# A change to a kernel

A Trainium2 kernel in raw Bass. Each change is traced through the code before it is run; then its result is given, and at the end why.

## The inputs

From the reference program:

~~~python
D_MODEL = 1024
BATCH = 1
SEQ = 256
DEPTH = 2
CHUNK = 64
N_MIXERS = 2
N_A_LAYERS = (DEPTH + 1) // 2
N_B_LAYERS = DEPTH // 2
EPS = 1e-6
RET_HEADS = 4
RET_QK_DIM = D_MODEL // RET_HEADS
RET_V_DIM = 2 * RET_QK_DIM
RET_V_WIDTH = RET_HEADS * RET_V_DIM
RET_IN_WIDTH = 2 * D_MODEL + 2 * RET_V_WIDTH
ROPE_BASE = 10000.0
SGU_BLOCK = 128
SGU_GROUPS = 8
SGU_FFN = 6 * D_MODEL
SGU_HALF = SGU_FFN // 2
SGU_GROUP_DIM = SGU_HALF // SGU_GROUPS
PEER_HEADS = 8
PEER_NKEYS = 128
PEER_EXPERTS = PEER_NKEYS * PEER_NKEYS
PEER_KEY_DIM = 256
PEER_HALF = PEER_KEY_DIM // 2
PEER_TOPK = 16
PEER_TOKEN_BLOCK = 128
DEPTH_2 = 1
MEM_LEN = 256
ATT_WIDTH = D_MODEL // 2
HEAD_DIM = 64
N_ATT_HEADS = ATT_WIDTH // HEAD_DIM
CONV_WIDTH = D_MODEL - ATT_WIDTH
CONV_K = 3
DILATED_PATTERNS = ((128, 1), (512, 4), (2048, 16))
N_MEM_HEADS = 4
MEM_HEAD_DIM = D_MODEL // N_MEM_HEADS
D_FF = 4 * D_MODEL
NORM_EPS = 1e-6
NEG_INF = -1e30
IN_COLS = 3 * ATT_WIDTH + 3 * CONV_WIDTH
def setup_inputs(seed=0):
    out = dict(first_inputs(seed))
    for name, value in second_inputs(seed + 1).items():
        if name != "x":
            out[name + "_2"] = value
    return out
def setup_inputs(seed=0):
    import zlib
    import numpy as np
    out = dict(_drawn_inputs(seed))
    spreads = {}
    factors = {'sgu_b_in': 4.619,
     'sgu_ln_g': 4.043,
     'sgu_ln_b': 7.774,
     'g_mix_2': 3.757,
     'g_attn_out_2': 8.0,
     'g_conv_out_2': 8.0,
     'g_xattn_2': 8.0,
     'g_mem_2': 8.0,
     'g_mlp_2': 4.993,
     'g_final_2': 2.736}
    for name, (base, spread) in spreads.items():
        noise = np.random.default_rng([zlib.crc32(name.encode()), seed]).standard_normal(out[name].shape)
        drawn = base * np.exp(spread * noise) if base else spread * noise
        out[name] = __import__('jax').numpy.asarray(drawn.astype(out[name].dtype))
    for name, factor in factors.items():
        out[name] = (out[name] * factor).astype(out[name].dtype)
    return out
~~~

## The kernel

This version passes the check below. Parts that the changes do not touch are left out, as marked.

~~~python
import collections
from contextlib import ExitStack
import numpy as np
import concourse.bass as bass
from concourse import mybir
F32 = mybir.dt.float32
F32R = mybir.dt.float32r
BF16 = mybir.dt.bfloat16
I32 = mybir.dt.int32
U32 = mybir.dt.uint32
ALU = mybir.AluOpType
ACT = mybir.ActivationFunctionType
AX_X = mybir.AxisListType.X
P = 128
D = 1024
S = 256
TT = S // P
KD = D // P
EPS = 1e-6
CHUNK = 64
RET_HEADS = 4
RET_QK = D // RET_HEADS
ROPE_BASE = 10000.0
HALF = 3072
CU = HALF // P
# ... lines 26 to 37 left out
R = 4
RH = 4
BN = 512
BK = 4
# ... lines 42 to 45 left out
LEAD = 7
ATT_PAIRS = 4
# ... lines 48 to 56 stand in the diff
MEM_AT = (63, 69)
# ... lines 58 to 66 left out
ALL = [(t, g) for t in range(TT) for g in range(2)]
# ... lines 68 to 82 left out
    at, before, held = [], [], {}
# ... lines 84 to 101 left out
    place, before, held = [], [], {}
# ... lines 103 to 123 left out
def small_in_order():
# ... lines 125 to 129 left out
    for l in range(2):
        hT = turned(1 + 2 * l)
# ... lines 132 to 146 left out
def two_blocks(nc, w, out):
    MATS = matrices(w)
    blocks, first_block_of = [], {}
    for name, ap, kt, ns in MATS:
        inner = len(ns) if name == ("w_out",) else 1
        for n in ns:
            first_block_of[name + (n,)] = len(blocks) + (n if inner > 1 else ns.index(n) * (kt // BK))
        places = [(n, kb) for n in ns for kb in k_order(name, kt)]
        for n, kb in sorted(places, key=lambda place: place[1]) if inner > 1 else places:
            blocks.append(ap[n, kb].rearrange("p (k n) -> p k n", k=BK))
    SUM = sums_in_order()
    SMALL = small_in_order()
    def block_of(mat, n, step):
        return first_block_of[mat + (n,)] + step * (2 if mat == ("w_out",) else 1)
    ends_sum, mat_ends = {}, {}
    for (name, _, kt, ns) in MATS:
        for n in ns:
            label = name + (n - 6 if name == ("sgu_v",) else n,)
            last = block_of(name, n, kt // BK - 1)
            ends_sum[last] = ("kv", n + 1) if name == ("mem_kv",) else ("sum", SUM[label] + 1)
# ... lines 167 to 169 left out
    query_first = [first_block_of[("query", l, 0)] for l in range(2)]
    paired = {i for l in range(2) for i in range(query_first[l] + 4, query_first[l] + 10)} | set(range(kv_first, kv_first + 10))
    high_at = [i % 2 if i in paired else i % RH for i in range(limit)]
    early = {query_first[l] + 4 + e: R + e for l in range(2) for e in range(2)}
    raw_at, in_ring = [], 0
    for i in range(limit):
        raw_at.append(early[i] if i in early else in_ring % R)
        in_ring += i not in early
    raw_before = [max((j for j in range(i) if raw_at[j] == raw_at[i]), default=None) for i in range(limit)]
    raw_count = [sum(raw_at[j] == raw_at[i] for j in range(i + 1)) for i in range(limit)]
# ... lines 180 to 183 left out
    ADA_AT, ADA_BEFORE = ada_places()
    with ExitStack() as ctx:
        def sb(name, shape, dt=F32):
            return ctx.enter_context(nc.sbuf_tensor(name, shape, dt))
        def sem(name):
            return ctx.enter_context(nc.semaphore(name))
# ... lines 190 to 198 left out
        ring_high = sb("ring_high", [P, RH, BK, BN], F32R)
# ... lines 200 to 216 left out
        def at(name, offset, *shape, dt=F32):
            assert offset + int(np.prod(shape)) <= ARENA, name
            return nc.alloc_sbuf_tensor_at(name, [P, *shape], dt, offset=arena_base + 4 * offset)[:]
        hT_high, hT_low = at("hT_high", 0, KD, S, dt=F32R), at("hT_low", 2048, KD, S, dt=F32R)
        hT = (hT_high, hT_low)
# ... lines 222 to 234 left out
        raws = [ring[:, i] for i in range(R)] + early_raw
        raw_lows = [ring_low[:, i] for i in range(R)] + early_low
        p_s, p_qT, p_keysT = at("p_s", 4096, 4, TT, 512), at("p_qT", 18432, 2, 4, S), at("p_keysT", 20480, 16, P)
        arena_rows = [at(f"uv{i}", 8192 + 2048 * i, 2, D) for i in range(6)]
        high_rows = [nc.alloc_sbuf_tensor_at(f"uv_high{i}", [P, 2, D], F32, offset=high_base + 8192 * (2 + i))[:] for i in range(2)]
# ... lines 240 to 245 stand in the diff
        p_ij, p_ijf, p_eq = at("p_ij", 23168, 2, TOPK, dt=U32), at("p_ijf", 23200, 2, TOPK), at("p_eq", 23232, 2, 256)
# ... lines 247 to 277 left out
        pair = [ctx.enter_context(nc.psum_tensor(f"pair{i}", [P, 2, 512], F32)) for i in range(3)]
        small = [ctx.enter_context(nc.psum_tensor(f"small{i}", [P, 512], F32)) for i in range(2)]
        w_in = [sem(f"w_in{i}") for i in range(R + 2)]
        w_high, w_low, w_low_pool = sem("w_high"), sem("w_low"), sem("w_low_pool")
        t_high = sem("t_high")
        w_used = sem("w_used")
        sum_ready = sem("sum_ready")
        sum_taken = [sem(f"sum_taken{i}") for i in range(3)]
        small_ready = sem("small_ready")
        small_taken = [sem(f"small_taken{i}") for i in range(2)]
        x_in, c_in, cst_in, bias_in = sem("x_in"), sem("c_in"), sem("cst_in"), sem("bias_in")
# ... lines 289 to 295 stand in the diff
        first_in = [sem(f"first_in{k}") for k in range(KD)]
# ... lines 297 to 304 left out
        keys_in = sem("keys_in")
# ... lines 306 to 312 stand in the diff
        sgu_in, ws_in, ws_zero, ln_in = sem("sgu_in"), sem("ws_in"), sem("ws_zero"), sem("ln_in")
# ... lines 314 to 324 left out
        def own(eng, step):
            count, pending = [0], {}
            def did(ins, signal=step, value=None):
                if signal is step:
                    count[0] += 1
                    value = count[0]
                ins.then_inc(signal, 1)
                pending[signal.name] = (signal, value)
            def settle():
                for signal, value in pending.values():
                    eng.wait_ge(signal, value)
                pending.clear()
            return did, settle
        def wait_block_free(eng, old):
            if old in ends_sum:
                which, value = ends_sum[old]
                eng.wait_ge(kv_ready if which == "kv" else sum_ready, value)
            else:
                eng.wait_ge(w_used, old + 1 - sum(e <= old for e in ends_sum))
        def block_after(mat, n):
            return min(mat_ends[mat + (n,)][0] + 2, limit - 1)
        def taken_sum(name):
            i = SUM[name]
            return sum_taken[i % 3], i // 3 + 1
        def taken_small(name):
            i = SMALL[name]
            return small_taken[i % 2], i // 2 + 1
        def sum_of(name):
            return pair[SUM[name] % 3]
        def small_of(name):
            return small[SMALL[name] % 2]
        kv_pair = (SUM[("peer", 1, 1)] + 1) % 3
        landed = {}
        loads = [0] * ROW_SLOTS
        for l in range(2):
            for s in range(TT * PICKS):
# ... lines 361 to 383 left out
        def load_ada(eng, j):
# ... lines 385 to 391 left out
            if ADA_AT[j] == ("arena", 17920) and old is None:
                eng.wait_ge(scores_ready, RET_HEADS)
# ... lines 394 to 401 left out
        def half(g):
            return slice(g * 512, (g + 1) * 512)
# ... lines 404 to 409 stand in the diff
        def _(sp):
# ... lines 411 to 416 left out
            for i in range(limit):
                if raw_before[i] is not None:
                    wait_block_free(sp, raw_before[i])
                if i in early:
                    l = query_first.index(i - 4 - early[i] + R)
                    if early[i] == R:
                        sp.wait_ge(sum_ready, SUM[("sgu_out", 1) if l else ("ret_out", 1)] + 1)
# ... lines 424 to 427 left out
                sp.dma_start(raws[raw_at[i]], blocks[i]).then_inc(w_in[raw_at[i]], 16)
# ... lines 429 to 437 left out
        def _(pool):
            def load_gain(dst, row, signal):
                pool.dma_start(dst, bc(row.rearrange("(a d) -> a d", a=1), [P, D])).then_inc(signal, 16)
            def gathers(l):
                for s in range(TT * PICKS):
# ... lines 443 to 446 left out
                    if s == OPEN_AT:
                        pool.wait_ge(small_ready, SMALL[("scores", l, 3, TT - 1)] + 1)
# ... lines 449 to 465 left out
            def lows(blocks_here):
                for i in blocks_here:
                    pool.wait_ge(w_high, i + 1)
                    nc.gpsimd.tensor_tensor(raw_lows[raw_at[i]], raws[raw_at[i]], ring_high[:, high_at[i]].bitcast(F32), ALU.subtract)\
                        .then_inc(w_low_pool, 1)
            def convolution():
# ... lines 472 to 481 left out
                pool.wait_ge(*taken_sum(("w_in", 3)))
# ... lines 483 to 523 left out
            pool.wait_ge(h_ready, h_count(7, 1, 1))
            load_gain(out_gain, w["g_final_2"], gain_in[1])
        @block.tensor
        def _(pe):
            def open_sum(name):
                i = SUM[name]
                if i >= 3:
                    pe.wait_ge(sum_taken[i % 3], i // 3)
            def open_small(name):
                i = SMALL[name]
                if i >= 2:
                    pe.wait_ge(small_taken[i % 2], i // 2)
            def split(i):
                if i in low_by_pool:
                    pe.wait_ge(w_low_pool, low_by_pool.index(i) + 1)
                else:
                    pe.wait_ge(w_low, low_by_dve.index(i) + 1)
                return ring_high[:, high_at[i]], raw_lows[raw_at[i]]
            def tile_of(lhs, k, t):
                return lhs[:, t, k, :] if len(lhs.shape) == 4 else lhs[:, k, t * P:(t + 1) * P]
            def tile_product(acc, mat, n, step, kb, lhs, t, first, last):
                high, low = split(block_of(mat, n, step))
                for k in range(BK):
                    kk = kb * BK + k
# ... lines 548 to 552 left out
            def rows_product(name, mat, n, lhs, kt, before=None, apart=0):
# ... lines 554 to 558 left out
                for step in range(len(order) - apart):
# ... lines 560 to 563 left out
                    mm.then_inc(sum_ready if step == end else w_used, 1)
                for t in range(TT if apart else 0):
                    for step in range(len(order) - apart, len(order)):
# ... lines 567 to 569 left out
                        if t == TT - 1:
                            mm.then_inc(sum_ready if step == end else w_used, 1)
                    if t == 0:
                        mm.then_inc(half_ready, 1)
            def columns_product(name, mat, n, rhs, kt=KD, before=None, parts=None, during=None, tiles=range(4)):
                parts = range(kt // BK) if parts is None else parts
                if 0 in parts and 0 in tiles:
                    open_sum(name)
                acc = sum_of(name)
                for kb in parts:
                    if before:
                        before(kb)
                    i = first_block_of[mat + (n,)] + kb
                    high, low = split(i)
                    for nt in tiles:
                        if during and kb == parts[0]:
                            during(nt)
                        for k in range(BK):
                            kk = kb * BK + k
                            n_tile = slice(nt * P, (nt + 1) * P)
                            for j, (a, b) in enumerate(((high, rhs[0]), (high, rhs[1]), (low, rhs[0]))):
                                mm = nc.tensor.matmul(acc[:, nt // 2, nt % 2 * S:(nt % 2 + 1) * S], a[:, k, n_tile], b[:, kk, :],
                                                      start=(kk == 0 and nt % 2 == 0 and j == 0), stop=(kk == kt - 1 and j == 2),
                                                      skip_group_check=True)
                    if tiles[-1] == 3:
                        mm.then_inc(sum_ready if kb == kt // BK - 1 else w_used, 1)
# ... lines 596 to 638 left out
            def keep_warm(name, count):
                open_sum(name)
                for _ in range(count):
                    nc.tensor.matmul(sum_of(name)[:, 0, :].rearrange("p (a b) -> p a b", b=P), ident[:],
                                     ones[:].unsqueeze(1).broadcast_to([P, 4, P]), start=True, stop=True)
# ... lines 644 to 651 left out
            def turn_rows(n, h, tiles=range(TT)):
                if TT - 1 in tiles:
                    keep_running(("hT", n, tiles[0], 0), FILL.get(n, 0))
                for t in tiles:
                    for g in range(2):
                        turn_group(n, h, t, g)
# ... lines 658 to 681 left out
            def retention():
# ... lines 683 to 689 left out
                for h in range(RET_HEADS):
                    name = ("ret_s", h)
                    pe.wait_ge(*taken_sum(("ret_in", h // 2)))
                    pe.wait_ge(*taken_sum(("ret_in", 2 + h // 2)))
# ... lines 694 to 701 left out
                    mm.then_inc(small_ready, 1)
                for h in range(RET_HEADS):
# ... lines 704 to 707 left out
                    pe.wait_ge(*taken_sum(("ret_in", 4 + h)))
# ... lines 709 to 713 left out
                    nc.tensor.matmul(acc[:, 1, :], r_sT[:, h, S:S + P], vh[:, 1, :], start=False, stop=True)\
                        .then_inc(sum_ready, 1)
                    if h == RET_HEADS - 2:
                        keep_running(("ygT", 0), 5)
                def turn_head(h):
                    pe.wait_ge(yg_ready, h + 1)
                    for b in (2 * h, 2 * h + 1):
# ... lines 721 to 725 left out
                        mm.then_inc(small_ready, 1)
                def next_head(kb):
                    if kb + 1 < RET_HEADS:
                        turn_head(kb + 1)
                    for b in (2 * kb, 2 * kb + 1):
                        pe.wait_ge(*taken_small(("ygT", b)))
                turn_head(0)
                rows_product(("ret_out", 0), ("ret_out",), 0, r_ygT, 16, next_head)
                rows_product(("ret_out", 1), ("ret_out",), 1, r_ygT, 16, lambda kb: sum_mod(6) if kb == 0 else None, apart=2)
# ... lines 735 to 779 stand in the diff
                    for t in range(TT):
                        name = ("scores", l, c, t)
                        open_small(name)
                        for q in range(4):
# ... lines 784 to 800 stand in the diff
                            scores(c)
                    if s == TAKE_AT[3] + 4:
                        sum_mod(7 + 4 * l)
                    if l == 1 and s in MEM_AT:
                        turn_rows(6, m_h, (MEM_AT.index(s),))
# ... lines 806 to 816 left out
                            first_tile(5, ("w_in", 2), ("w_in",), 2, step)
# ... lines 818 to 820 left out
                for i in range(UNITS):
# ... lines 822 to 840 left out
                    if h == PEER_HEADS - 1:
                        pe.wait_ge(uv_used, (l * TT + t + 1) * PICKS)
                        pe.sem_inc(sum_ready, 1)
            def memory_block(c, kb):
                if c == 0 and kb == 0:
                    wait_hT(6)
                    last = max(i for i in SUM.values() if i < SUM[("peer", 1, 0)] and i % 3 == kv_pair)
                    pe.wait_ge(sum_taken[kv_pair], last // 3 + 1)
                if c and kb == 0:
                    pe.wait_ge(kv_taken, c)
                acc = pair[kv_pair]
                high, low = split(first_block_of[("mem_kv", c)] + kb)
                for k in range(BK):
                    kk = kb * BK + k
                    if c < 2:
                        for nt in range(4):
                            n_tile = slice(nt * P, (nt + 1) * P)
                            for j, (a, b) in enumerate(((high, hT[0]), (high, hT[1]), (low, hT[0]))):
                                mm = nc.tensor.matmul(acc[:, nt // 2, nt % 2 * S:(nt % 2 + 1) * S], a[:, k, n_tile], b[:, kk, :],
                                                      start=(kk == 0 and nt % 2 == 0 and j == 0), stop=(kk == KD - 1 and j == 2),
                                                      skip_group_check=True)
# ... lines 862 to 867 left out
                mm.then_inc(kv_ready if kb == 1 else w_used, 1)
            def sgu():
# ... lines 870 to 880 left out
                def mix(b):
# ... lines 882 to 889 left out
                    mm.then_inc(small_ready, 1)
# ... lines 891 to 907 left out
                second_tile(5, ("w_in", 2), ("w_in",), 2)
# ... lines 909 to 990 left out
                def scores(h):
                    name = ("matt", h)
                    open_sum(name)
                    acc = sum_of(name)
                    for t in range(TT):
                        for e in range(2):
                            mm = nc.tensor.matmul(acc[:, t, 0:S], n_qT[:, 2 * h + e, t * P:(t + 1) * P],
                                                  m_kT[:, 2 * h + e, :], start=(e == 0), stop=(e == 1))
                    mm.then_inc(sum_ready, 1)
# ... lines 1000 to 1060 left out
        def _(dve):
# ... lines 1062 to 1065 left out
            def lows(upto):
                while split_blocks[0] <= upto:
                    i = split_blocks[0]
                    if i not in low_by_pool:
                        dve.wait_ge(w_high, i + 1)
                        did(V.tensor_tensor(raw_lows[raw_at[i]], raws[raw_at[i]], ring_high[:, high_at[i]].bitcast(F32), ALU.subtract),
                            w_low, low_by_dve.index(i) + 1)
                    split_blocks[0] += 1
            lowered = [0]
            def low_of(dst, high, full, name=None, signal=(dve_step, None)):
                lowered[0] += 1
                dve.wait_ge(t_high, lowered[0])
                did(V.tensor_tensor(dst, full, high.bitcast(F32), ALU.subtract), *(taken_small(name) if name else signal))
            def lows_hT(n, groups=ALL):
                for t, g in groups:
                    name = ("hT", n, t, g)
                    place = (slice(None), slice(4 * g, 4 * g + 4), slice(t * P, (t + 1) * P))
                    low_of(hT_low[place], hT_high[place], small_of(name)[:, :].rearrange("p (k t) -> p k t", t=P), name)
            ada_done = [0]
            def adas(count):
                for j in range(ada_done[0], ada_done[0] + count):
                    v, k = 2 + j // KD, j % KD
                    rows = ada_rows[ADA_AT[j]]
# ... lines 1089 to 1093 left out
                    if k == KD - 1 and v > 2:
                        dve.wait_ge(small_ready, SMALL[("mod", v - 1, 1)] + 1)
# ... lines 1096 to 1103 left out
            def scale_row(v):
                scaled[0] += 1
                dve.wait_ge(mod_gain_in, 16 * scaled[0])
                for half in range(2):
                    name, part = ("mod", v, half), slice(half * 512, (half + 1) * 512)
                    dve.wait_ge(small_ready, SMALL[name] + 1)
# ... lines 1110 to 1113 left out
            def norm(n, src, dst, scale, shift=None, shift_mod=None, begun=False):
# ... lines 1115 to 1129 left out
                for t, g in ALL:
# ... lines 1131 to 1133 left out
                    else:
                        ins = V.scalar_tensor_tensor(out=dst[:, t, half(g)], in0=dst[:, t, half(g)], scalar=rstd[:, t:t + 1], in1=shift[:, half(g)],
# ... lines 1136 to 1143 stand in the diff
                for g in range(2):
# ... lines 1145 to 1149 left out
            def wait_tile(name, t):
                if t == 0:
                    dve.wait_ge(half_ready, {("ret_out", 1): 1, ("sgu_out", 1): 2, ("down", 1): 3}[name])
                else:
                    dve.wait_ge(sum_ready, SUM[name] + 1)
            def last_product_and_norm(n, name, tmp, gate, h, scale, shift, shift_mod):
                wait_mod(dve, shift_mod)
                for t in range(TT):
                    wait_tile(name, t)
                    xc = x[:, t, 512:D]
                    did(V.tensor_tensor(tmp[:, t, :], sum_of(name)[:, t, :], gate[:, 512:D], ALU.mult),
                        *(taken_sum(name) if t else (dve_step, None)))
                    settle()
                    did(V.tensor_tensor(xc, xc, tmp[:, t, :], ALU.add))
                    settle()
# ... lines 1165 to 1173 stand in the diff
                    xc = x[:, t, half(g)]
                    did(V.tensor_tensor(xc, xc, sum_of(name)[:, t, :], ALU.add), *(taken_sum(name) if t else (dve_step, None)))
# ... lines 1176 to 1182 left out
            def add_product(name, c, tmp, gate=None):
                dve.wait_ge(sum_ready, SUM[name] + 1)
# ... lines 1185 to 1194 left out
            def first_modulations():
# ... lines 1196 to 1198 left out
                for k in range(KD):
                    rows, before = [first_rows[i].rearrange("p a d -> p (a d)") for i in (k, k - 1)]
# ... lines 1201 to 1212 left out
                for v in range(2):
                    rows = first_rows[KD - 1][:, 1 - v, :]
# ... lines 1215 to 1324 left out
            def choose(l, i, step):
# ... lines 1326 to 1329 left out
                rows = [p_s[:, h // 2, t, h % 2 * 256 + p * P:h % 2 * 256 + (p + 1) * P] for p in range(2)]
# ... lines 1331 to 1382 left out
                    chose(V.tensor_tensor(p_idx[:, h * TOPK:(h + 1) * TOPK], p_ef, p_i[:, 1, :], ALU.add), idx_ready, unit + 1)
# ... lines 1384 to 1390 stand in the diff
                    sq = [P, h8, width]
                    picks = slice(part * h8, (part + 1) * h8)
# ... lines 1393 to 1408 left out
                dve.wait_ge(first_scores, l + 1)
# ... lines 1410 to 1420 left out
                chose_before()
# ... lines 1422 to 1428 stand in the diff
                rows_of(1, TOPK, idx_ready, l * UNITS + 1)
# ... lines 1430 to 1435 left out
            def dot(l, s):
                dve.wait_ge(*landed[l, s])
                n = l * TT * PICKS + s
                u = uv_rows[SLOT[l][s]][:, 0, :]
# ... lines 1440 to 1449 stand in the diff
                    if l == 0 and i == WS_UNIT - 1:
                        dve.wait_ge(ws_in, 16)
                        did(V.memset(s_wsT[CHUNK:P, :, 0:CHUNK], 0.0), ws_zero, 1)
                    for k in range(TOPK):
# ... lines 1454 to 1459 left out
                            choose(l, i + 1, k + LEAD)
# ... lines 1461 to 1468 stand in the diff
                        if l == 1 and s == MEM_NORM_AT + 2:
                            norm(6, m_h, m_h, m_row_gain, begun=True)
                        if l == 1 and s - 3 in MEM_AT:
                            t = MEM_AT.index(s - 3)
# ... lines 1473 to 1805 left out
        def _(act):
# ... lines 1807 to 1809 left out
            def highs(upto):
                while split_blocks[0] <= upto:
                    i = split_blocks[0]
                    if high_before[i] is not None:
                        wait_block_free(act, high_before[i])
                    act.wait_ge(w_in[raw_at[i]], 16 * raw_count[i])
                    did(A.activation(ring_high[:, high_at[i]], raws[raw_at[i]], ACT.Copy), w_high, i + 1)
                    split_blocks[0] += 1
            raised = [0]
            def high_of(dst, full):
                raised[0] += 1
                did(A.activation(dst, full, ACT.Copy), t_high, raised[0])
# ... lines 1822 to 1865 left out
            def final_tile_root(t):
# ... lines 1867 to 1869 left out
                did(A.activation(root[:, one], ms[:, one], ACT.Sqrt, scale=1.0 / D, bias=eps[:, 0:1]), final_root, t + 1)
            def take_hT(n, groups=ALL):
                for t, g in groups:
                    name = ("hT", n, t, g)
# ... lines 1874 to 1879 stand in the diff
            def take_sum(name, dst, func=ACT.Copy):
                act.wait_ge(sum_ready, SUM[name] + 1)
                did(A.activation(dst, sum_of(name)[:, :, :], func), *taken_sum(name))
# ... lines 1883 to 1888 left out
            def retention():
# ... lines 1890 to 1907 left out
                def yg_high(h):
                    for b in (2 * h, 2 * h + 1):
                        act.wait_ge(small_ready, SMALL[("ygT", b)] + 1)
                        high_of(r_ygT[0][:, 2 * b:2 * b + 2, :].rearrange("p f t -> p (f t)"), small_of(("ygT", b))[:, :])
                for h in range(RET_HEADS):
                    act.wait_ge(sum_ready, SUM[("ret_y", h)] + 1)
# ... lines 1914 to 1924 left out
                    did(A.activation(hs[:, 4:6], hs[:, 2:4], ACT.Sqrt), y_root, h + 1)
                    if h:
# ... lines 1927 to 1944 stand in the diff
                def take_query(c):
                    take_sum(("query", l, c), columns(p_qT[:, c % 2]))
# ... lines 1947 to 1963 stand in the diff
                        act.wait_ge(kv_ready, c + 1)
                        dst = columns(m_kT[:, 4 * c:4 * c + 4, :]) if c < 2 else m_v[:, :, (c - 2) * 512:(c - 1) * 512]
                        did(A.activation(dst, pair[kv_pair][:, :, :], ACT.Copy), kv_taken, c + 1)
                    for k in range(TOPK):
# ... lines 1968 to 1979 left out
                        did(A.activation(p_diag[:, n % DIAGS, :], ident[:], ACT.Copy, scale=p_w[:, d:d + 1]), diag_ready, n + 1)
# ... lines 1981 to 1995 stand in the diff
                        if l == 1 and k == 10 and KV_UNIT <= i < KV_UNIT + 8:
                            highs(kv_first + i - KV_UNIT + 2)
                        if l == 1 and s - 2 in MEM_AT:
                            t = MEM_AT.index(s - 2)
# ... lines 2000 to 2014 left out
            def sgu():
# ... lines 2016 to 2021 left out
                for c in range(6):
# ... lines 2023 to 2026 left out
                    act.wait_ge(sum_ready, SUM[name] + 1)
# ... lines 2028 to 2037 left out
                for b in range(CU // 2):
                    if b and b % 2 == 0:
                        highs(first_block_of[("sgu_out", 0)] + b // 2 + 1)
                    act.wait_ge(us_ready, b + 1)
                    high_of(s_us[0][:, 2 * b:2 * b + 2, :], s_t[:, 4 + 2 * (b % 2):6 + 2 * (b % 2), :])
# ... lines 2043 to 2055 stand in the diff
                    stat = b_stat[:, b % 2]
                    for t in range(TT):
# ... lines 2058 to 2097 left out
                for t in range(TT):
                    act.wait_ge(small_ready, SMALL[("att_rows", t)] + 1)
# ... lines 2100 to 2244 left out
~~~

## The check

Each version is built for the chip and then run in the instruction-level simulator with its race detector on. The run must end, and the outputs must be finite and agree with the reference within bounds. A version can fail by a data race, a semaphore race, a deadlock, NaN or inf, wrong values, a read of memory that it has not written, or a refusal by the build. The simulator fills memory that was never written with NaN and refuses most reads of bytes that still belong to an earlier tile.

## Change 1, to the kernel above

~~~diff
--- before.py
+++ after.py
@@ -48,9 +48,10 @@
 WS_UNIT = 6
 OPEN_AT = 68
 KV_UNIT = 4
-PIECES = (2, 6, 10, 14, 18, 22, 26, 30, 33, 36, 39, 42, 45, 48, 51, 54)
-TAKE_AT = {2: 32, 3: 56}
-HIGH_AT = (0, 5, 17, 32, 44, 57)
+PIECES = (0, 1, 2, 3) + tuple(range(8, 56, 3))
+TAKE_AT = {1: 5, 2: 31, 3: 55}
+HIGH_AT = {20: 6, 32: 7, 44: 8, 56: 9}
+LOW_AT = {0: 3, 5: 4, 12: 5, 21: 6, 33: 7, 45: 8, 57: 9}
 EXIT_AT = 170
 ROOT_AT = 184
 TURN_AT = 200
@@ -240,6 +241,7 @@
         uv_rows = arena_rows + high_rows + [spare[:]]
         p_h = nc.alloc_sbuf_tensor_at("p_h", [P, TT, D], F32, offset=gain_base)[:]
         p_tmp = at("p_tmp", 5120, D)
+        p_hT = at("p_hT", 17408, KD, P)
         p_row, p_top, p_pos = at("p_row", 22528, 2, NKEYS), at("p_top", 22784, 2, TOPK), at("p_pos", 22816, 2, TOPK, dt=U32)
         p_posf = at("p_posf", 22848, 2, TOPK)
         p_cand, p_best, p_at = at("p_cand", 22880, TOPK, TOPK), at("p_best", 23136, TOPK), at("p_at", 23152, TOPK, dt=U32)
@@ -289,7 +291,7 @@
         rope_in, decay_in = sem("rope_in"), sem("decay_in")
         gain_in = [sem("gain_in0"), sem("gain_in1")]
         mix_gain_in, half_ready, x_half = sem("mix_gain_in"), sem("half_ready"), sem("x_half")
-        head_ready, head_taken = sem("head_ready"), sem("head_taken")
+        head_ready, head_taken, query_head = sem("head_ready"), sem("head_taken"), sem("query_head")
         final_rows, final_sq, final_ms, final_root = sem("final_rows"), sem("final_sq"), sem("final_ms"), sem("final_root")
         c_ready, ones_ready = sem("c_ready"), sem("ones_ready")
         x_ready, root_ready, h_ready = sem("x_ready"), sem("root_ready"), sem("h_ready")
@@ -306,7 +308,8 @@
         exit_half, x_exit = sem("exit_half"), sem("x_exit")
         best_ready, exp_ready, idx_ready = sem("best_ready"), sem("exp_ready"), sem("idx_ready")
         first_idx_ready, gate_ready = sem("first_idx_ready"), sem("gate_ready")
-        first_scores, first_found = sem("first_scores"), sem("first_found")
+        first_scores, first_found, first_copied = sem("first_scores"), sem("first_found"), sem("first_copied")
+        first_tile_low = sem("first_tile_low")
         uv_in = [sem(f"uv_in{i}") for i in range(ROW_SLOTS)]
         dot_ready, diag_ready, uv_used = sem("dot_ready"), sem("diag_ready"), sem("uv_used")
         choice_step = sem("choice_step")
@@ -404,6 +407,8 @@
         def wait_mod(eng, v):
             for half in range(2):
                 eng.wait_ge(*taken_small(("mod", v, half)))
+        highs_before = {1: KD + 2 * RET_HEADS + 1}
+        highs_before[3] = highs_before[1] + 2 + len(ALL) + CU // 2 + 1
         block = ctx.enter_context(nc.Block())
         bc = lambda ap, shape: ap.broadcast_to(shape)
         @block.sync
@@ -735,45 +740,46 @@
             def peer(l):
                 n = 1 + 2 * l
                 turn_rows(n, p_h, (0,))
-                keep_warm(("query", l, 0), 4)
-                turn_rows(n, p_h, (1,))
-                keep_warm(("query", l, 0), 1)
-                def head_product(l, head):
-                    name, mat = ("query", l, 0), ("query", l)
-                    if head == 0:
-                        open_sum(name)
+                first = first_block_of[("query", l, 0)]
+                def first_head():
+                    name = ("query", l, 1)
+                    open_sum(name)
                     for kb in range(2):
-                        for t in range(TT):
-                            pe.wait_ge(*taken_small(("hT", n, t, kb)))
-                        high, low = split(first_block_of[mat + (0,)] + kb)
-                        for nt in (2 * head, 2 * head + 1):
+                        pe.wait_ge(*taken_small(("hT", n, 0, kb)))
+                        pe.wait_ge(w_in[raw_at[first + kb]], 16 * raw_count[first + kb])
+                        for nt in range(2):
                             for k in range(BK):
-                                kk = kb * BK + k
-                                n_tile = slice(nt * P, (nt + 1) * P)
-                                for j, (a, b) in enumerate(((high, hT[0]), (high, hT[1]), (low, hT[0]))):
-                                    mm = nc.tensor.matmul(sum_of(name)[:, head, nt % 2 * S:(nt % 2 + 1) * S], a[:, k, n_tile], b[:, kk, :],
-                                                          start=(kk == 0 and nt % 2 == 0 and j == 0), stop=(kk == KD - 1 and j == 2),
+                                mm = nc.tensor.matmul(sum_of(name)[:, 0, nt * P:(nt + 1) * P], raws[raw_at[first + kb]][:, k, nt * P:(nt + 1) * P],
+                                                      p_hT[:, kb * BK + k, :], start=(kb == 0 and k == 0 and nt == 0), stop=(kb == 1 and k == BK - 1),
+                                                      skip_group_check=True)
+                    mm.then_inc(head_ready, 1)
+                def head_terms(terms, heads):
+                    name = ("query", l, 0)
+                    for term in terms:
+                        for kb in range(2):
+                            high, low = ring_high[:, high_at[first + kb]], raw_lows[raw_at[first + kb]]
+                            if term == 0:
+                                pe.wait_ge(w_high, first + kb + 1)
+                            elif term == 2:
+                                split(first + kb)
+                            a, b = ((high, hT[0]), (high, hT[1]), (low, hT[0]))[term]
+                            for nt in [2 * head + e for head in heads for e in range(2)]:
+                                for k in range(BK):
+                                    kk = kb * BK + k
+                                    n_tile = slice(nt * P, (nt + 1) * P)
+                                    mm = nc.tensor.matmul(sum_of(name)[:, nt // 2, nt % 2 * S:(nt % 2 + 1) * S], a[:, k, n_tile], b[:, kk, :],
+                                                          start=(term == 0 and kk == 0 and nt % 2 == 0), stop=(term == 2 and kk == KD - 1),
                                                           skip_group_check=True)
-                        if head and kb == 0:
-                            mm.then_inc(w_used, 1)
-                    mm.then_inc(sum_ready if head else head_ready, 1)
-                def head_scores(l, head):
-                    pe.wait_ge(keys_in, 16 * (l + 1))
-                    pe.wait_ge(head_taken, l + 1) if head == 0 else pe.wait_ge(*taken_sum(("query", l, 0)))
-                    if head:
-                        pe.wait_ge(first_found, l + 1)
-                    for t in range(TT):
-                        name = ("scores", l, 0, t)
-                        if head == 0:
-                            open_small(name)
+                            if term == 2 and heads == (1,) and kb == 0:
+                                mm.then_inc(w_used, 1)
+                    return mm
+                def head_scores(rows, t, heads):
+                    for head in heads:
                         for part in range(2):
                             q = 2 * head + part
-                            mm = nc.tensor.matmul(small_of(name)[:, q * P:(q + 1) * P], p_qT[:, 0, q, t * P:(t + 1) * P],
+                            mm = nc.tensor.matmul(rows[:, q * P:(q + 1) * P], p_qT[:, 0, q, t * P:(t + 1) * P],
                                                   p_keysT[:, q, :], start=True, stop=True)
-                        if head:
-                            mm.then_inc(small_ready, 1)
-                        elif t == 0:
-                            mm.then_inc(first_scores, 1)
+                    return mm
                 def scores(c):
                     pe.wait_ge(keys_in, 16 * (l + 1))
                     pe.wait_ge(*taken_sum(("query", l, c)))
@@ -784,17 +790,33 @@
                             mm = nc.tensor.matmul(small_of(name)[:, q * P:(q + 1) * P], p_qT[:, c % 2, q, t * P:(t + 1) * P],
                                                   p_keysT[:, 4 * c + q, :], start=True, stop=True)
                         mm.then_inc(small_ready, 1)
-                head_product(l, 0)
-                head_scores(l, 0)
-                head_product(l, 1)
-                head_scores(l, 1)
-                columns_product(("query", l, 1), ("query", l), 1, hT)
+                first_head()
+                pe.wait_ge(keys_in, 16 * (l + 1))
+                pe.wait_ge(head_taken, l + 1)
+                head_scores(sum_of(("query", l, 1))[:, 1, :], 0, (0,)).then_inc(first_scores, 1)
+                turn_rows(n, p_h, (1,))
+                open_sum(("query", l, 0))
+                for g in range(2):
+                    pe.wait_ge(t_high, highs_before[n] + g + 1)
+                head_terms((0,), (0, 1))
+                pe.wait_ge(first_tile_low, l + 1)
+                for g in range(2):
+                    pe.wait_ge(*taken_small(("hT", n, 1, g)))
+                head_terms((1,), (0, 1))
+                head_terms((2,), (0,)).then_inc(query_head, 1)
+                head_terms((2,), (1,)).then_inc(sum_ready, 1)
+                pe.wait_ge(first_found, l + 1)
+                pe.wait_ge(first_copied, l + 1)
+                columns_product(("query", l, 1), ("query", l), 1, hT, parts=(0,), tiles=(0,))
+                pe.wait_ge(*taken_sum(("query", l, 0)))
+                for t in range(TT):
+                    open_small(("scores", l, 0, t))
+                    head_scores(small_of(("scores", l, 0, t)), t, (0, 1) if t else (1,)).then_inc(small_ready, 1)
+                columns_product(("query", l, 1), ("query", l), 1, hT, parts=(0,), tiles=(1, 2, 3))
                 def between(s):
-                    if s == 2:
-                        scores(1)
                     if s in PIECES:
-                        piece = PIECES.index(s)
-                        c, kb, nt = 2 + piece // 8, piece // 4 % 2, piece % 4
+                        piece = PIECES.index(s) + 4
+                        c, kb, nt = 1 + piece // 8, piece // 4 % 2, piece % 4
                         columns_product(("query", l, c), ("query", l), c, hT, parts=(kb,), tiles=(nt,))
                     for c in TAKE_AT:
                         if s == TAKE_AT[c] + 2:
@@ -1136,8 +1158,6 @@
                                                      op0=ALU.mult, op1=ALU.add)
                     did(ins, h_ready, h_count(n, t, g))
             def finish_tile(n, t, h, shift):
-                if n in (1, 3) and t == 1:
-                    lows_hT(n, ((0, 0), (0, 1)))
                 dve.wait_ge(root_ready, norm_count(n, t))
                 did(V.reciprocal(rstd[:, t:t + 1], root[:, t:t + 1]))
                 settle()
@@ -1165,9 +1185,8 @@
                     dve.sem_inc(x_ready, 1)
                     did(V.tensor_tensor(h[:, t, 512:D], xc, scale[:, 512:D], ALU.mult))
                     settle()
-                    if t == 0:
-                        lows(query_first[n // 2])
                     finish_tile(n, t, h, shift)
+                low_of(hT_low[:, :, 0:P], hT_high[:, :, 0:P], p_hT, signal=(first_tile_low, n // 2 + 1))
             def product_by_halves(n, name, g, scale):
                 dve.wait_ge(sum_ready, SUM[name] + 1)
                 for t in range(TT):
@@ -1384,7 +1403,7 @@
             def choose_first(l):
                 h8 = TOPK // 2
                 name = ("scores", l, 0, 0)
-                raw = [small_of(name)[:, p * P:(p + 1) * P] for p in range(2)]
+                raw = [sum_of(("query", l, 1))[:, 1, p * P:(p + 1) * P] for p in range(2)]
                 cand8 = p_cand.rearrange("p a b -> p (a b)")[:, 0:h8 * h8]
                 eq4 = p_eq.rearrange("p a (b c) -> p a b c", c=TOPK)
                 def rows_of(part, width, *signal):
@@ -1422,7 +1441,9 @@
                 chose(V.max_index(p_at[:, 0:8], p_best[:, 0:8], cand8))
                 chose_before()
                 rows_of(0, h8, first_idx_ready, l + 1)
-                dve.wait_ge(*taken_small(name))
+                lows_hT(1 + 2 * l, ((1, 0), (1, 1)))
+                lows(query_first[l] + 2)
+                dve.wait_ge(first_copied, l + 1)
                 for step in (2, 3, 4, 5, 6, 8, 9, 10):
                     choose(l, 0, step)
                 chose_before()
@@ -1440,10 +1461,7 @@
                 V.tensor_tensor_reduce(out=u, in0=u, in1=p_h[:, s // PICKS, :], scale=1.0, scalar=0.0, op0=ALU.mult, op1=ALU.add,
                                        accum_out=p_dot[:, n % DOTS:n % DOTS + 1]).then_inc(dot_ready, 1)
             def peer(l):
-                n = 1 + 2 * l
-                lows_hT(n, ((1, 0), (1, 1)))
                 first = query_first[l]
-                lows(first + 3)
                 choose_first(l)
                 settle()
                 for i in range(UNITS):
@@ -1461,8 +1479,8 @@
                         if i + 2 < UNITS and k >= late:
                             choose(l, i + 2, k - late)
                         s = i * TOPK + k
-                        if s - 1 in HIGH_AT:
-                            lows(first + 4 + HIGH_AT.index(s - 1))
+                        if s in LOW_AT:
+                            lows(first + LOW_AT[s])
                         if l == 1 and s == MEM_NORM_AT - 2:
                             dve.wait_ge(mem_in, 16)
                             dve.sem_inc(x_ready, TT)
@@ -1874,6 +1892,10 @@
                     act.wait_ge(small_ready, SMALL[name] + 1)
                     high_of(hT_high[:, 4 * g:4 * g + 4, t * P:(t + 1) * P],
                             small_of(name)[:, :].rearrange("p (k t) -> p k t", t=P))
+            def take_first_tile(n):
+                for g in range(2):
+                    name = ("hT", n, 0, g)
+                    take_small(name, p_hT[:, 4 * g:4 * g + 4, :], small_of(name)[:, :].rearrange("p (k t) -> p k t", t=P))
             def take_small(name, dst, src):
                 act.wait_ge(small_ready, SMALL[name] + 1)
                 did(A.activation(dst, src, ACT.Copy), *taken_small(name))
@@ -1927,18 +1949,17 @@
                         yg_high(h - 1)
                 highs(first_block_of[("ret_out", 0)] + 2)
                 yg_high(RET_HEADS - 1)
-                highs(first_block_of[("ret_out", 1)] + 3)
+                highs(query_first[0] + 1)
                 first_half_root(1)
-                highs(block_after(("ret_out",), 1))
                 load_keys(0)
                 last_half_root(1, 0)
-                take_hT(1, ((0, 0), (0, 1)))
+                take_first_tile(1)
                 last_half_root(1, 1)
+                high_of(hT_high[:, :, 0:P], p_hT)
             def load_keys(l):
                 act.dma_start(p_keysT, w["keys_turned"][l]).then_inc(keys_in, 16)
             def peer(l):
                 n = 1 + 2 * l
-                take_hT(n, ((1, 0), (1, 1)))
                 def exponentials(i):
                     act.wait_ge(best_ready, l * UNITS + i + 1)
                     did(A.activation(p_e, p_d, ACT.Exp), exp_ready, l * UNITS + i + 1)
@@ -1947,17 +1968,25 @@
                 def take_scores(c):
                     for t in range(TT):
                         name = ("scores", l, c, t)
-                        take_small(name, p_s[:, c, t, :], small_of(name)[:, :])
+                        heads = slice(0 if c or t else S, 512)
+                        take_small(name, p_s[:, c, t, heads], small_of(name)[:, heads])
                 first = query_first[l]
+                act.wait_ge(head_ready, l + 1)
+                did(A.activation(p_qT[:, 0, 0:2, 0:P], sum_of(("query", l, 1))[:, 0, 0:S].rearrange("p (a t) -> p a t", t=P), ACT.Copy), head_taken, l + 1)
+                assert raised[0] == highs_before[n]
+                take_hT(n, ((1, 0), (1, 1)))
+                act.wait_ge(first_scores, l + 1)
+                did(A.activation(p_s[:, 0, 0, 0:S], sum_of(("query", l, 1))[:, 1, 0:S], ACT.Copy), first_copied, l + 1)
                 highs(first + 3)
-                act.wait_ge(head_ready, l + 1)
-                did(A.activation(p_qT[:, 0, 0:2, :].rearrange("p a t -> p (a t)"), sum_of(("query", l, 0))[:, 0, :], ACT.Copy), head_taken, l + 1)
+                act.wait_ge(query_head, l + 1)
+                did(A.activation(p_qT[:, 0, 0:2, :].rearrange("p a t -> p (a t)"), sum_of(("query", l, 0))[:, 0, :], ACT.Copy))
                 act.wait_ge(sum_ready, SUM[("query", l, 0)] + 1)
                 did(A.activation(p_qT[:, 0, 2:4, :].rearrange("p a t -> p (a t)"), sum_of(("query", l, 0))[:, 1, :], ACT.Copy),
                     *taken_sum(("query", l, 0)))
+                highs(first + 4)
                 take_scores(0)
                 exponentials(0)
-                take_query(1)
+                highs(first + 5)
                 for i in range(UNITS):
                     if l == 1 and i - KV_UNIT in (2, 4, 6, 8):
                         c = (i - KV_UNIT) // 2 - 1
@@ -1981,15 +2010,13 @@
                         if k == (6 if i == 0 else 4) and i + 1 < UNITS:
                             exponentials(i + 1)
                         if s in HIGH_AT:
-                            highs(first + 4 + HIGH_AT.index(s))
-                        if s == 3:
-                            take_scores(1)
+                            highs(first + HIGH_AT[s])
                         if l == 1 and s == MEM_NORM_AT:
                             norm_root(6, m_h)
                         for c in TAKE_AT:
                             if s == TAKE_AT[c]:
                                 take_query(c)
-                            if s == TAKE_AT[c] + 4:
+                            if s == TAKE_AT[c] + 3:
                                 take_scores(c)
                         if s == TAKE_AT[3] + 6:
                             take_mod(7 + 4 * l)
@@ -2043,13 +2070,14 @@
                     if b == 1:
                         highs(first_block_of[("sgu_out", 0)] + 1)
                 highs(block_after(("sgu_out",), 0))
-                highs(first_block_of[("sgu_out", 1)] + 5)
+                highs(query_first[1])
                 first_half_root(3)
-                highs(block_after(("sgu_out",), 1))
                 load_keys(1)
                 last_half_root(3, 0)
-                take_hT(3, ((0, 0), (0, 1)))
+                highs(query_first[1] + 1)
+                take_first_tile(3)
                 last_half_root(3, 1)
+                high_of(hT_high[:, :, 0:P], p_hT)
             def hybrid():
                 def exponentials(b):
                     act.wait_ge(smax_ready, b + 1)
~~~

### Trace

1. Hunks in order.
- Constants: `PIECES` has 20 entries (0..3, then 8, 11, …, 53). `TAKE_AT` gains c=1. `HIGH_AT` becomes a map, and `LOW_AT` is a new one.
- `p_hT`: arena 17408..18432, F32.
- Semaphores `query_head`, `first_copied`, `first_tile_low`; table `highs_before`.
- PE `peer`: `first_head` (fp32, in the pair of query 1), `head_terms`, `head_scores`; query 1 split between a prologue and `between`.
- DVE: lows of tile 0 moved after both tiles; `choose_first` reads `sum_of(("query", l, 1))[:, 1]`; `LOW_AT` drives `lows`.
- ACT: `take_first_tile`, one `high_of` from `p_hT`, two partial copies, `take_query(1)` moved into the loop.
- ACT at the end of `retention` and `sgu`: moved `highs`.

2. Does `p_hT` meet other bytes? `arena_rows[4]` covers 16384..18432 and contains it; `p_qT` starts at 18432. Gathers need indices from `choose_first`. Before that, DVE has read `p_hT` in `low_of`, which waited for ACT's `high_of`. PE's reads lead through `head_ready`, `head_taken` and `first_scores` to DVE. The gather is ordered after all three readers. Tenants from retention and SGU are in lines left out.

3. Are the new matmul operands legal and written? `first_head` waits `taken_small(("hT", n, 0, kb))` and `w_in[raw_at[first + kb]]`; `raws` and `p_hT` are both F32. Output is 256 columns of bank 0. The start at nt=0 clears the bank's bits, so nt=1's first matmul overwrites, by the Trainium skill's PSUM page. `head_terms` starts at kk=0 on nt 0 and 2, and tiles 1 and 3 overwrite for the same reason. Terms 1 and 2 accumulate. This is sound.

4. The t_high counts. `highs_before[1]` = 8+8+1 = 17; `highs_before[3]` = 17+2+4+12+1 = 36. `assert raised[0] == highs_before[n]` checks both at build; the earlier raises are partly left out. On both engines the order is one raise from `p_hT`, then (1,0), (1,1), so `lowered` and `raised` agree.

5. Prologue for a cycle. ACT takes tile 0; PE runs `first_head`; ACT signals `head_taken`; PE signals `first_scores` and turns tile 1; ACT takes tile 1 and signals `first_copied`; `highs(first + 3)` follows. DVE's `lows(query_first[l] + 2)` needs w_high up to first+3, which ACT gives before it waits `query_head`. PE term 2 then runs. No cycle here.

6. Do two engines read one bank at once? ACT's copy of `[:, 1, 0:S]` waits `first_scores`, and so does DVE's `choose_first` reading `raw`. No printed wait orders the two reads. The Trainium skill's PSUM page says that two reads of one bank and quadrant by different engines collide. ACT also goes through `take_hT` of tile 1 first, so overlap depends on timing. This is a possible fault, not a certain one.

7. p_qT: PE reads head 0 for t=1 after `taken_sum(("query", l, 0))`, carried by ACT's second copy; the first copy precedes it on ACT's queue. The Trainium skill's PSUM page calls ScalarE's queue strict FIFO, so this is probably ordered.

8. Block counts. First: w_used at term 2, heads (1,), kb 0. first+1: sum_ready. first+2: w_used from tiles (1,2,3), as `tiles[-1] == 3`. first+3: sum_ready at piece 7, s=3. Pieces: s=0..3 give c=1, kb=1, nt=0..3; s=8 gives piece 8, c=2, kb=0; s=53 gives piece 23, c=3, kb=1, nt=3. `HIGH_AT[20]=6` needs first+4 free, used up at s=17. `LOW_AT[21]=6` precedes s=32. These agree.

9. The pair of query 1 during the loop. Query 1 now ends at PE's s=3 and is taken at ACT's s=5 (`TAKE_AT` 1: 5). Before, `take_query(1)` stood ahead of ACT's loop and query 1 was complete before PE's. Which pair does ("peer", l, 0) use? `sums_in_order` is left out, but the passing kernel fixes it. There are three pairs, index `SUM[name] % 3`. sum_ready is one counter, and waits use SUM+1, so SUM follows completion order: queries 0, 1, 2, 3, then peer 0, which finishes only when `h == PEER_HEADS - 1` (`pe.sem_inc(sum_ready, 1)`).

10. In the passing kernel queries 2 and 3 are computed inside the loop (old `PIECES` 2..54, takes 32 and 56) while peer 0 accumulates 1024 columns, a whole pair. So peer 0's pair differs from those of queries 2 and 3. With consecutive indices q..q+3 for the queries, the only residue left is that of query 1, and peer 0 at q+4 has it: (q+4) % 3 = (q+1) % 3. `kv_pair = (SUM[("peer", 1, 1)] + 1) % 3` agrees: it is query 3's pair, and `memory_block` waits for the last SUM below peer 0 with that residue.

11. Can peer 0 start before query 1 is taken? `open_sum` for peer 0, with i = q+4, waits `sum_taken[i % 3] >= i // 3`, which is query 1's taken value. That increment comes from ACT at s=5, after `act.wait_ge(sum_ready, SUM[("query", l, 1)] + 1)`. PE increments that only in `between(3)`. If PE opens peer 0 for pick s=0, it waits before it reaches `between(3)`: PE waits for ACT, ACT for PE.

12. Could peer 0 be opened after s=3? The opening lines (822 to 840) are left out. PE's s runs with ACT's: PE `scores(c)` at TAKE+2, ACT's `take_scores` at TAKE+3. Picks accumulate per s from a few row slots, so an opening at the first pick is the natural reading. A lag of four or more picks is not excluded, but no printed line suggests one. No hunk alters SUM or the accumulation.

13. The other loop margin: PE `scores(1)` at s=7 and ACT's take at s=8. DVE's use of unit 2 begins at `k >= late`, whose value is left out. This is tighter than the old s=2 and s=3, and would also hang if late were small enough. The trace does not need it.

14. Weighing. The read pair in step 6 depends on timing. The cycle in steps 9 to 11 holds on every schedule if peer 0 is opened at its first pick: query 1 still owns the pair that peer 0 needs, and its last four tiles are queued behind that opening. If instead no wait guarded the pair, accumulation would mix with query 1 and give wrong values. The forecast is a deadlock in the first peer layer, with the hidden opening line as the remaining doubt.

Verdict before the run: it deadlocks (chance of passing: 24 in 100).

### Result

The version failed with a data race.

~~~text
PsumBankConflict: PSUM bank conflict (core 0): Activation READ(pair1) and the earlier DVE READ(pair1) both use PSUM bank 3, partitions 0-31, and nothing orders them: the earlier instruction is DVE instruction #198 and engine Activation is only synchronized with DVE instructions through #193.
Prior Instruction I-11321 : DVE MaxIndex out=[dt.uint32@p_pos_105_set+16:[[32, 128], [1, 8]]] in=[dt.float32@p_top_104_set+16:[[32, 128], [1, 8]], dt.float32@pair1_set+640:[[1024, 128], [1, 128]]]  update:S[first_found]++1
Current Instruction I-15445 : ACT Activation wait:S[first_scores]>=1 out=[dt.float32@p_s_89_set:[[4096, 128], [1, 256]]] in=[dt.float32@pair1_set+512:[[1024, 128], [1, 256]], 0, 1, 0] func=ActivationFunctionType.Copy  update:S[first_copied]++1
~~~

## Trying a fix

Step 6 found this. The MaxIndex is DVE instruction #198, reading pair1_set+640 and raising `first_found`; the Activation reads pair1_set+512, waiting only `first_scores`. Activation knows DVE through #193. It must wait for `first_found` before the copy that raises `first_copied`.

~~~diff
--- before.py
+++ after.py
@@ -1977,4 +1977,5 @@
                 take_hT(n, ((1, 0), (1, 1)))
                 act.wait_ge(first_scores, l + 1)
+                act.wait_ge(first_found, l + 1)
                 did(A.activation(p_s[:, 0, 0, 0:S], sum_of(("query", l, 1))[:, 1, 0:S], ACT.Copy), first_copied, l + 1)
                 highs(first + 3)
~~~

The MaxIndex that raises `first_found` is likely the last DVE read of `raw`; the old tensor code also trusted that count. DVE awaits `first_copied` only after `first_found`, so the new wait closes no cycle. The remaining risk is the one of steps 9 to 11: if ("peer", l, 0) is opened before `between(3)`, query 1 still holds its pair and the run hangs. That opening is left out, so passing is only moderately likely. Chance of passing: 60 in 100.

The patched version deadlocked.

~~~text
DeadlockException: Deadlock detected!
simulate(): machine quiescent with 19 timeline(s) still parked — deadlock:
  core 0 I-11460: parked on SemWait { wait: SyncWait { sync_type: semaphore, id: 195, ant_name: Some("uv_in6"), wait_mode: sem_ge_imm, wait_value: Some(16), wait_reg: None }, receive_overhead_ns: 7 }
  core 0 I-11462: parked on DeviceAcquire { device: Engine { engine: DVE, component: WAIT_STAGE }, role: OTHER, parts: DeviceParts { mask: 65535, mode: 0 } }
  core 0 I-11464: parked on DeviceAcquire { device: Engine { engine: DVE, component: WAIT_STAGE }, role: OTHER, parts: DeviceParts { mask: 65535, mode: 0 } }
  core 0 I-11465: parked on DeviceAcquire { device: Engine { engine: DVE, component: WAIT_STAGE }, role: OTHER, parts: DeviceParts { mask: 65535, mode: 0 } }
[cut]
~~~

### A second try, on top of the first

The bank conflict is gone; the first patch held, and a second fault that it hid shows. The printed part, cut at its end, has DVE instruction I-11460 waiting for `uv_in6` at 16, so no gather has landed in row slot 6. That slot is `high_rows[0]`, `ring_high` slot 2; the gather likely waits for query 1, which the change ends at `between(3)`. Steps 9 to 11 likely give the blocker: ("peer", l, 0) needs query 1's pair taken, ACT takes it at s=5, and PE finishes it only after opening the peer sum. PIECES entries 0 to 3 and `TAKE_AT[1]` set this off. Query 1 must be finished and taken before the loops. Its last low, `LOW_AT[0]`, must then come before DVE's first dot; `scores(1)` and its take return to picks 2 and 3.

~~~diff
--- before.py
+++ after.py
@@ -49,8 +49,8 @@
 OPEN_AT = 68
 KV_UNIT = 4
-PIECES = (0, 1, 2, 3) + tuple(range(8, 56, 3))
-TAKE_AT = {1: 5, 2: 31, 3: 55}
+PIECES = tuple(range(8, 56, 3))
+TAKE_AT = {2: 31, 3: 55}
 HIGH_AT = {20: 6, 32: 7, 44: 8, 56: 9}
-LOW_AT = {0: 3, 5: 4, 12: 5, 21: 6, 33: 7, 45: 8, 57: 9}
+LOW_AT = {5: 4, 12: 5, 21: 6, 33: 7, 45: 8, 57: 9}
 EXIT_AT = 170
 ROOT_AT = 184
@@ -814,7 +814,10 @@
                     head_scores(small_of(("scores", l, 0, t)), t, (0, 1) if t else (1,)).then_inc(small_ready, 1)
                 columns_product(("query", l, 1), ("query", l), 1, hT, parts=(0,), tiles=(1, 2, 3))
+                columns_product(("query", l, 1), ("query", l), 1, hT, parts=(1,))
                 def between(s):
+                    if s == 2:
+                        scores(1)
                     if s in PIECES:
-                        piece = PIECES.index(s) + 4
+                        piece = PIECES.index(s) + 8
                         c, kb, nt = 1 + piece // 8, piece // 4 % 2, piece % 4
                         columns_product(("query", l, c), ("query", l), c, hT, parts=(kb,), tiles=(nt,))
@@ -1443,5 +1446,5 @@
                 rows_of(0, h8, first_idx_ready, l + 1)
                 lows_hT(1 + 2 * l, ((1, 0), (1, 1)))
-                lows(query_first[l] + 2)
+                lows(query_first[l] + 3)
                 dve.wait_ge(first_copied, l + 1)
                 for step in (2, 3, 4, 5, 6, 8, 9, 10):
@@ -1989,4 +1992,5 @@
                 exponentials(0)
                 highs(first + 5)
+                take_query(1)
                 for i in range(UNITS):
                     if l == 1 and i - KV_UNIT in (2, 4, 6, 8):
@@ -2013,4 +2017,6 @@
                         if s in HIGH_AT:
                             highs(first + HIGH_AT[s])
+                        if s == 3:
+                            take_scores(1)
                         if l == 1 and s == MEM_NORM_AT:
                             norm_root(6, m_h)
~~~

With query 1 complete and taken before the pick loops, the peer sum can open and the rows in `ring_high` can be gathered, as in the passing kernel. ACT raises block first+3 before DVE lowers it, and `exponentials(0)` precedes `take_query(1)`, so no new cycle appears. Sixteen pieces from index 8 still cover queries 2 and 3. What remains is a race in bytes under `p_hT`, mostly in layer 1, whose tenants are left out, or a hidden count; passing is somewhat likelier than not. Chance of passing: 64 in 100.

The patched version passed the check.

The run confirms that the check passes, though not on a chip. It cures both faults: the reads are ordered, and query 1 ends before the picks. It gives up spreading query 1 over them. In the second try, "must then come before DVE's first dot" is unproven: no run kept `LOW_AT[0]` with query 1 finished before the loops. That query 1 "must be finished and taken before the loops" is unproven too: the run shows only that this order suffices. What slot 6's gather awaits and where the peer sum opens were guessed. PE's wait for `first_found` is now redundant.

## Why change 1 failed

The rule that decides the first fault stands in the Trainium skill's PSUM page: two engines that access one bank and quadrant at the same time conflict, ScalarE and VectorE reads included. In the passing kernel PE waited for `first_found` before the head-1 scores and their `small_ready`, which ACT's `take_scores(0)` waits for. If the reads overlap on a chip, the page gives `PSUM_COLLISION` and mostly wrong data, so harm is possible there. This kernel was not run on a chip.

The second fault is a deadlock. Its rule is that an engine must not wait for a count whose increment needs work standing later in that engine's own queue. Peer 0 shares query 1's pair, so PE's opening of it waits for ACT's take, and that take waits for query 1's last tiles. Before the change `take_query(1)` stood ahead of ACT's loop, and PE had finished query 1 before its own. The run with the reads ordered did hang, and moving that work back ended the hang. The exact ring, through the opening or through the gather for slot 6, rests on left-out lines.

The trace in hindsight. Step 6 found the exact pair of reads, then closed it as "a possible fault, not a certain one", and step 14 ranked it below the cycle. It assumed that the reads must coincide in time. The check runs with a race detector, and the message objects to missing order. "No printed wait orders the two reads" was already decisive. The reads also come first: both precede the pick loop, where the cycle of steps 9 to 11 would begin.

The forecast deadlock was nonetheless likely right as a second fault. Once the reads were ordered, the run hung at the picks, and the patched version, with query 1 finished and taken before them, passed. The printed part of the message named a row slot's semaphore, `uv_in6`, and not the peer sum, so steps 9 to 11 are supported but not proven link by link.

To carry over. When two engines access one PSUM bank and quadrant, reads included, check that waits order one access after the other, directly or through other engines. A semaphore that both wait for does not order them against each other. An unordered pair of reads on one bank and quadrant already fails this check, whether or not the reads would overlap in time. A race reported first can hide a deadlock: after curing it, check any work moved into a loop against the waits that stand before it.
